# A change to a kernel

A Trainium2 kernel in Tile. Each change is traced through the code before it is run; then its result is given, and at the end why.

## The inputs

From the reference program:

~~~python
D_MODEL = 1024
BATCH = 1
SEQ = 128
DEPTH = 2
DEC_BATCH = 1
DEC_SEQ = 512
PAST_LEN = 128
GRID_W = 64
CONV_W = 512
N_HEADS = 8
HEAD_DIM = 64
ATTN_W = N_HEADS * HEAD_DIM
POOL_W = 512
POOL_SIZES = (2, 4, 8, 16)
POOL_GROUP = POOL_W // len(POOL_SIZES)
N_BRANCH = 3
BRANCH_W = 512
WIN_H_MAX = 8
WIN_W = 16
Q_BLK_W = 16
K_BAND_W = Q_BLK_W + WIN_W
CTX_Q_BLOCK = 128
D_FF = 2816
CONV_K = 3
EPS = 1e-6
IN_W = 3 * CONV_W + 3 * ATTN_W + POOL_W + N_BRANCH * D_MODEL
kernel_name = "hybrid_diffusion_prefix_trunk_step"
F32 = jnp.float32
_drawn_inputs = setup_inputs
def setup_inputs(seed: int = 0) -> dict:
    key = jax.random.key(seed)
    ks = jax.random.split(key, 24)
    nrm = jax.random.normal
    D = D_MODEL
    return {
        "x_prompt": nrm(ks[0], (BATCH, SEQ, D), F32),
        "x_sample": nrm(ks[1], (DEC_BATCH, DEC_SEQ, D), F32),
        "cache_kv": nrm(ks[2], (DEC_BATCH, DEPTH, 2, N_HEADS, PAST_LEN, HEAD_DIM), F32),
        "c": nrm(ks[3], (DEC_BATCH, D), F32),
        "c_ctx": nrm(ks[4], (D,), F32),
        "w_mod": nrm(ks[5], (DEPTH, D, 6 * D), F32) * (0.5 * D ** -0.5),
        "b_mod": nrm(ks[6], (DEPTH, 6 * D), F32) * 0.02,
        "g_norm1": 1.0 + 0.02 * nrm(ks[7], (DEPTH, D), F32),
        "g_norm2": 1.0 + 0.02 * nrm(ks[8], (DEPTH, D), F32),
        "w_in": nrm(ks[9], (DEPTH, D, IN_W), F32) * D ** -0.5,
        "conv_w": nrm(ks[10], (DEPTH, CONV_K, CONV_W), F32) * CONV_K ** -0.5,
        "rpb": nrm(ks[11], (DEPTH, N_HEADS, 2 * WIN_H_MAX - 1, 2 * WIN_W - 1), F32) * 0.1,
        "pool_w": nrm(ks[12], (DEPTH, len(POOL_SIZES), POOL_GROUP, POOL_GROUP), F32) * POOL_GROUP ** -0.5,
        "pool_scale": 1.0 + 0.02 * nrm(ks[13], (DEPTH, POOL_W), F32),
        "w_branch": nrm(ks[14], (DEPTH, N_BRANCH, BRANCH_W, D), F32) * BRANCH_W ** -0.5,
        "w_out": nrm(ks[15], (DEPTH, D, D), F32) * D ** -0.5,
        "ffn_w_up": nrm(ks[16], (DEPTH, D, 2 * D_FF), F32) * D ** -0.5,
        "ffn_conv": nrm(ks[17], (DEPTH, CONV_K, D_FF), F32) * CONV_K ** -0.5,
        "ffn_w_down": nrm(ks[18], (DEPTH, D_FF, D), F32) * D_FF ** -0.5,
        "g_final": 1.0 + 0.02 * nrm(ks[19], (D,), F32),
    }
def setup_inputs(seed=0):
    import zlib
    import numpy as np
    out = dict(_drawn_inputs(seed))
    spreads = {}
    factors = {'cache_kv': 3.418,
     'g_norm1': 2.813,
     'g_norm2': 6.731,
     'rpb': 23.856,
     'pool_scale': 8.0,
     'g_final': 8.174}
    for name, (base, spread) in spreads.items():
        noise = np.random.default_rng([zlib.crc32(name.encode()), seed]).standard_normal(out[name].shape)
        drawn = base * np.exp(spread * noise) if base else spread * noise
        out[name] = __import__('jax').numpy.asarray(drawn.astype(out[name].dtype))
    for name, factor in factors.items():
        out[name] = (out[name] * factor).astype(out[name].dtype)
    return out
~~~

## The kernel

This version passes the check below.

~~~python
from contextlib import ExitStack
import numpy as np
import concourse.bacc as bacc
import concourse.bass as bass
import concourse.tile as tile
from concourse import mybir
from concourse._compat import with_exitstack
from concourse.bass_utils import run_bass_kernel_spmd
F32 = mybir.dt.float32
F32R = mybir.dt.float32r
AF = mybir.ActivationFunctionType
ALU = mybir.AluOpType
P = 128
D = 1024
KD = D // P
L = 2
NLAT = 512
NCTX = 128
N = NLAT + NCTX
HALF = 320
HL = 256
HC = 64
DFF = 2816
KF = DFF // P
EPS = 1e-6
BIG = 1e30
BAND = (0, 8, 24, 32)
VAR = (0, 1, 1, 2)
NTMP = 8
NRAW = 3
NW = 2
NLEAD = 2
FTAGS = [("qk", 10)] * 10 + [("vm", 9)] * 9 + [("yc", 8)] * 3
VECN = {"b_mod": 48, "g1": 8, "g2": 8, "conv_w": 12, "ffn_conv": 66, "pool_scale": 4, "g_final": 8}
VEC = {}
NVEC = 0
for _name, _n in VECN.items():
    VEC[_name] = NVEC
    NVEC += _n * (1 if _name == "g_final" else 2)
PARTS = ((0, 11), (11, 22))
KSPLIT = (6, 5)
PADW = 644
LAT0, CTX0 = 1, 515
PPW = 672
PLAT0, PCTX0 = 8, 536
def halves(ap, n):
    return ap.rearrange("p (c n) -> p c n", c=2)
@with_exitstack
def hybrid_kernel(ctx: ExitStack, tc: tile.TileContext, a):
    nc = tc.nc
    const = ctx.enter_context(tc.tile_pool(name="const", bufs=1))
    wp = ctx.enter_context(tc.tile_pool(name="wp", bufs=1))
    act = ctx.enter_context(tc.tile_pool(name="act", bufs=1))
    sm = ctx.enter_context(tc.tile_pool(name="sm", bufs=3))
    psm = ctx.enter_context(tc.tile_pool(name="psm", bufs=3, space=bass.MemoryType.PSUM))
    pss = ctx.enter_context(tc.tile_pool(name="pss", bufs=2, space=bass.MemoryType.PSUM))
    dram = ctx.enter_context(tc.tile_pool(name="dram", bufs=1, space=bass.MemoryType.DRAM))
    ident = const.tile([P, P], F32, name="ident")
    nc.scalar.dma_start(ident, a["ident"])
    mask = const.tile([P, 3, 256], F32, name="mask")
    nc.scalar.dma_start(mask, a["mask"])
    ones = const.tile([P, 1], F32, name="ones")
    nc.vector.memset(ones, 1.0)
    bms = []
    for i in range(2):
        t = const.tile([P, 3, 384], F32, name=f"bm{i}")
        nc.gpsimd.memset(t[:, :, 256:384], 0.0)
        bms.append(t)
    vecs = const.tile([P, NVEC], F32, name="vecs")
    for name, n in VECN.items():
        for l in range(1 if name == "g_final" else L):
            o = VEC[name] + l * n
            nc.scalar.dma_start(vecs[:, o:o + n], a[name] if name == "g_final" else a[name][l])
    def vec(name, l, i, n=1):
        o = VEC[name] + l * VECN[name] + i
        return vecs[:, o:o + n]
    mod = [const.tile([P, 48, 2], F32, name=f"mod{l}") for l in range(L)]
    scale1 = [const.tile([P, 2, 8, 2], F32, name=f"scale1_{l}") for l in range(L)]
    xs = dram.tile([P, KD, N], F32, name="xs")
    count = [0]
    def uid(s):
        count[0] += 1
        return f"{s}_{count[0]}"
    def big(tag, bufs, dt=F32):
        return act.tile([P, N], dt, tag=tag, bufs=bufs, name=uid(tag))
    def tmp(dt=F32, width=N):
        t = act.tile([P, PPW], dt, tag="tmp", bufs=NTMP, name=uid("tmp"))
        return t[:, :width]
    def mmps():
        return psm.tile([P, 2, 512], F32, tag="mm", name=uid("mm"))
    def smps():
        return pss.tile([P, 512], F32, tag="ps", name=uid("ps"))
    def block(src, n=1024):
        raw = wp.tile([P, 1024], F32, tag="raw", bufs=NRAW, name=uid("raw"))
        nc.sync.dma_start(raw[:, :n], src)
        hi = wp.tile([P, 1024], F32R, tag="hi", bufs=NW, name=uid("hi"))
        lo = wp.tile([P, 1024], F32R, tag="lo", bufs=NW, name=uid("lo"))
        nc.scalar.copy(hi[:, :n], raw[:, :n])
        nc.vector.tensor_tensor(lo[:, :n], raw[:, :n], hi[:, :n].bitcast(F32), ALU.subtract)
        return hi, lo
    def cols(blk, k, w=P):
        return blk[0][:, k * w:(k + 1) * w], blk[1][:, k * w:(k + 1) * w]
    def gemm(ps, wts, xt, chunks=(0, 1)):
        n = len(wts)
        for k in range(n):
            (wh, wl), (xh, xl) = wts[k], xt[k]
            for c in chunks:
                nc.tensor.matmul(ps[:, c, :HALF], lhsT=wh, rhs=xh[:, c * HALF:(c + 1) * HALF],
                                 start=(k == 0), stop=False)
            for c in chunks:
                nc.tensor.matmul(ps[:, c, :HALF], lhsT=wh, rhs=xl[:, c * HALF:(c + 1) * HALF],
                                 start=False, stop=False)
            for c in chunks:
                nc.tensor.matmul(ps[:, c, :HALF], lhsT=wl, rhs=xh[:, c * HALF:(c + 1) * HALF],
                                 start=False, stop=(k == n - 1))
    def split(src, hi, lo):
        nc.scalar.copy(hi, src)
        nc.vector.tensor_tensor(lo, src, hi.bitcast(F32), ALU.subtract)
    def load_cond():
        out = []
        for name in ("c", "c_ctx"):
            ts = []
            for i in range(2):
                t = big("yc", 8)
                nc.sync.dma_start(t[:, :512], a[name][:, i * 512:(i + 1) * 512].to_broadcast([P, 512]))
                nc.scalar.activation(t[:, :512], t[:, :512], AF.Silu)
                ts.append(t)
            out.append(ts)
        return out
    def mod_block(l, i, cond):
        raw = wp.tile([P, 1024], F32, tag="raw", bufs=NRAW, name=uid("raw"))
        nc.sync.dma_start(raw, a["w_mod"][l, i])
        acc = sm.tile([P, 2, 2], F32, tag="macc", name=uid("macc"))
        scr = tmp(width=512)
        for s in range(2):
            for hf in range(2):
                nc.vector.scalar_tensor_tensor(
                    scr, raw[:, hf * 512:(hf + 1) * 512], 1.0, cond[s][hf][:, :512],
                    ALU.mult, ALU.mult, accum_out=acc[:, s, hf:hf + 1])
        nc.vector.scalar_tensor_tensor(
            mod[l][:, i, :], acc[:, :, 0], vec("b_mod", l, i), acc[:, :, 1], ALU.add, ALU.add)
    def mod_scale(l, which, k):
        i = (1, 4)[which] * 8 + k
        nc.vector.tensor_scalar(scale1[l][:, which, k, :], mod[l][:, i, :], 1.0,
                                vec(("g1", "g2")[which], l, k), ALU.add, ALU.mult)
    def rstd(x, c):
        sl = slice(c * HALF, (c + 1) * HALF)
        acc = None
        for k in range(KD):
            sq = act.tile([P, 384], F32, tag="s", bufs=4, name=uid("sq"))[:, :HALF]
            nc.scalar.activation(sq, x[k][:, sl], AF.Square)
            if acc is None:
                acc = sq
            else:
                nc.vector.tensor_tensor(acc, acc, sq, ALU.add)
        st = smps()
        blks = (0, 128, 192)
        for b, o in enumerate(blks):
            nc.tensor.matmul(st[:, b:b + 1], lhsT=acc[:, o:o + P], rhs=ones, start=True, stop=True)
        v = sm.tile([P, 3], F32, tag="rv", name=uid("rv"))
        r = sm.tile([P, 3], F32, tag="rr", name=uid("rr"))
        t = sm.tile([P, 3], F32, tag="rt", name=uid("rt"))
        nc.vector.tensor_scalar(v, st[:, :3], 1.0 / D, EPS, ALU.mult, ALU.add)
        nc.scalar.activation(t, v, AF.Sqrt)
        nc.vector.reciprocal(r, t)
        nc.vector.tensor_tensor(t, v, r, ALU.mult)
        nc.vector.tensor_tensor(t, t, r, ALU.mult)
        nc.vector.tensor_scalar(t, t, -0.5, 1.5, ALU.mult, ALU.add)
        nc.vector.tensor_tensor(r, r, t, ALU.mult)
        rb = smps()
        for b, (o, w) in enumerate(((0, 128), (128, 128), (256, 64))):
            nc.tensor.matmul(rb[:, o:o + w], lhsT=r[:, b:b + 1].to_broadcast([P, P]),
                             rhs=ident[:, P - w:], start=True, stop=True)
        return rb
    def norm_half(x, c, l, which, h, before=None):
        rb = rstd(x, c)
        for k in range(KD):
            if before is not None:
                before(k)
            t = act.tile([P, 384], F32, tag="s", bufs=4, name=uid("xr"))[:, :HALF]
            nc.vector.tensor_tensor(t, rb[:, :HALF], x[k][:, c * HALF:(c + 1) * HALF], ALU.mult)
            sh = mod[l][:, (0, 3)[which] * 8 + k, :]
            sc = scale1[l][:, which, k, :]
            for s, (o, w) in enumerate(((0, HL), (HL, HC))):
                if s == 1 or k % 2:
                    nc.vector.tensor_scalar(t[:, o:o + w], t[:, o:o + w], sc[:, s:s + 1], sh[:, s:s + 1],
                                            ALU.mult, ALU.add)
                else:
                    nc.scalar.activation(t[:, o:o + w], t[:, o:o + w], AF.Identity,
                                         bias=sh[:, s:s + 1], scale=sc[:, s:s + 1])
            hh, hl = h[k]
            split(t, hh[:, c * HALF:(c + 1) * HALF], hl[:, c * HALF:(c + 1) * HALF])
    def pair_tiles(n, tag, bufs):
        return [(big(tag, bufs, F32R), big(tag, bufs, F32R)) for _ in range(n)]
    def lat(t):
        return t.rearrange("p (c n) -> p c n", c=2)[:, :, 0:HL]
    def ctxv(t):
        return t.rearrange("p (c n) -> p c n", c=2)[:, :, HL:HALF]
    def h2(t, w):
        return t.rearrange("p (c n) -> p c n", c=2)
    def proj_in(l, i, h):
        blk = block(a["w_in"][l, i])
        ps = mmps()
        gemm(ps, [cols(blk, k) for k in range(KD)], h)
        return ps
    def leading(n, src, h, order=(0, 1)):
        blks = [block(src(i)) for i in range(n)]
        pss_ = [mmps() for _ in range(n)]
        for c in order:
            for b, p in zip(blks, pss_):
                gemm(p, [cols(b, k) for k in range(KD)], h, chunks=(c,))
        return pss_
    def padded():
        t = tmp(width=PADW)
        nc.gpsimd.memset(t[:, 0:1], 0.0)
        nc.gpsimd.memset(t[:, 513:515], 0.0)
        nc.gpsimd.memset(t[:, 643:644], 0.0)
        return t
    def pad_views(t):
        return (h2(t[:, LAT0:LAT0 + NLAT], HL), h2(t[:, CTX0:CTX0 + NCTX], HC))
    def dwconv(t, name, l, i, n):
        acc = tmp(width=PADW)
        w = [vec(name, l, j * n + i) for j in range(3)]
        inner = slice(1, PADW - 1)
        nc.scalar.activation(acc[:, inner], t[:, inner], AF.Copy, scale=w[1])
        nc.vector.scalar_tensor_tensor(acc[:, inner], t[:, 0:PADW - 2], w[0], acc[:, inner], ALU.mult, ALU.add)
        nc.vector.scalar_tensor_tensor(acc[:, inner], t[:, 2:PADW], w[2], acc[:, inner], ALU.mult, ALU.add)
        return acc
    def load_x(src):
        out = []
        for k in range(KD):
            t = big("mx", 8)
            nc.sync.dma_start(t, src[:, k, :])
            out.append(t)
        return out
    def qkv(l, h, more):
        qs, ks = [], []
        def evac_q(ps):
            q = big("qk", 10)
            blocked = q[:, 0:NLAT].rearrange("p (j r i) -> p r j i", j=4, i=16)
            for c in range(2):
                nc.scalar.activation(blocked[:, 4 * c:4 * c + 4],
                                     ps[:, c, 0:HL].rearrange("p (r j i) -> p r j i", j=4, i=16), AF.Copy, scale=-0.125)
            nc.scalar.activation(h2(q[:, NLAT:], HC), ps[:, :, HL:HALF], AF.Copy, scale=-0.125)
            qs.append(q)
        def evac_k(ps):
            t = len(ks)
            kt = big("qk", 10)
            nc.scalar.copy(h2(kt[:, :NLAT], HL), ps[:, :, 0:HL])
            nc.scalar.copy(h2(kt[:, NLAT:], HC), ps[:, :, HL:HALF])
            nc.sync.dma_start(a["o_k"][l, t * P:(t + 1) * P, :], kt[:, NLAT:])
            ks.append(kt)
        for p in leading(NLEAD, lambda i: a["w_in"][l, 12 + i], h):
            evac_q(p)
            more()
        for t in range(NLEAD, 4):
            evac_q(proj_in(l, 12 + t, h))
            more()
        for t in range(4):
            evac_k(proj_in(l, 16 + t, h))
            more()
        vps = [mmps() for _ in range(3)]
        for b in range(4):
            blk = block(a["w_v"][l, b])
            for i in range(5):
                o = vps[i // 2][:, i % 2, :]
                tok = slice(i * P, (i + 1) * P)
                for kk in range(2):
                    k = 2 * b + kk
                    wh, wl = cols(blk, kk, 512)
                    xh, xl = h[k]
                    nc.tensor.matmul(o, lhsT=xh[:, tok], rhs=wh, start=(k == 0), stop=False)
                    nc.tensor.matmul(o, lhsT=xh[:, tok], rhs=wl, start=False, stop=False)
                    nc.tensor.matmul(o, lhsT=xl[:, tok], rhs=wh, start=False, stop=(k == KD - 1))
        vn = []
        for i in range(5):
            t = big("mx", 8)
            (nc.scalar.copy if i % 2 else nc.vector.tensor_copy)(t[:, :512], vps[i // 2][:, i % 2, :])
            vn.append(t)
        vb = [[big("vm", 9) for _ in range(2)] for _ in range(4)]
        vc = big("vm", 9)
        nc.sync.dma_start(vc[0:64, :512], vn[2][0:64, :512])
        nc.sync.dma_start(vc[64:128, :512], vn[4][64:128, :512])
        place = ((0, 0), (0, 64), (1, 0), (1, 64), (2, 64), (3, 0), (3, 64), (4, 0))
        for j in range(4):
            for r in range(8):
                ti, po = place[r]
                po += BAND[j]
                nc.sync.dma_start(vb[j][r // 4][(r % 4) * 32:(r % 4) * 32 + 32, :512], vn[ti][po:po + 32, :512])
        nc.sync.dma_start(a["o_v"][l], vc[:, :512])
        return qs, ks, vb, vc
    def softmax(s_ps, w, bias):
        s = act.tile([P, 384], F32, tag="s", bufs=4, name=uid("s"))
        m = sm.tile([P, 1], F32, tag="m", name=uid("m"))
        z = sm.tile([P, 1], F32, tag="z", name=uid("z"))
        if bias is not None:
            nc.vector.tensor_tensor_reduce(s[:, :w], s_ps[:, :w], bias, 1.0, 3e38, ALU.add, ALU.min, accum_out=m)
            src = s[:, :w]
        else:
            nc.vector.tensor_reduce(m, s_ps[:, :w], axis=mybir.AxisListType.X, op=ALU.min)
            src = s_ps[:, :w]
        nc.scalar.activation(s[:, :w], src, AF.Exp, bias=m, scale=-1.0, accum_out=z)
        nc.vector.reciprocal(z, z)
        nc.vector.tensor_scalar(s[:, :w], s[:, :w], z, None, ALU.mult)
        return s
    def attention(l, qs, ks, vb, vc):
        kc = act.tile([P, 4, P], F32, tag="kc", bufs=1, name=uid("kc"))
        nc.sync.dma_start(kc, a["kc"][l])
        vca = act.tile([P, 512], F32, tag="vca", bufs=1, name=uid("vca"))
        nc.sync.dma_start(vca, a["vc"][l])
        ya = []
        for t in range(4):
            yt = tmp()
            for e in range(2):
                bm = bms[e]
                nc.sync.dma_start(bm[:, :, 0:256], a["bias"][l, 2 * t + e])
                nc.gpsimd.tensor_tensor(bm[:, :, 0:256], mask, bm[:, :, 0:256], ALU.subtract)
            for j in range(4):
                pt = act.tile([P, 3, 2, P], F32, tag="pt", bufs=2, name=uid("pt"))
                for e in range(2):
                    hs = slice(e * 64, e * 64 + 64)
                    sp = smps()
                    q = qs[t][hs, j * P:(j + 1) * P]
                    kb = ks[t][hs, 0:NLAT].rearrange("p (r w) -> p r w", w=64)[:, :, BAND[j]:BAND[j] + 32]
                    nc.tensor.matmul(sp[:, 0:256].rearrange("p (r c) -> p r c", c=32), lhsT=q, rhs=kb,
                                     start=True, stop=True)
                    nc.tensor.matmul(sp[:, 256:384], lhsT=q, rhs=kc[hs, t, :], start=True, stop=True)
                    s = softmax(sp, 384, bms[e][:, VAR[j], :])
                    tp = smps()
                    for b in range(3):
                        nc.tensor.transpose(tp[:, b * P:(b + 1) * P], s[:, b * P:(b + 1) * P], ident)
                    nc.scalar.copy(pt[:, :, e, :], tp[:, :384].rearrange("p (b q) -> p b q", b=3))
                y = smps()
                for b in range(3):
                    v = vb[j][b] if b < 2 else vca
                    nc.tensor.matmul(y[:, 0:256], lhsT=v[:, t * P:(t + 1) * P],
                                     rhs=pt[:, b].rearrange("p e q -> p (e q)"), start=(b == 0), stop=(b == 2))
                for e in range(2):
                    hs = slice(e * 64, e * 64 + 64)
                    nc.vector.tensor_copy(
                        yt[hs].rearrange("p (c n) -> p c n", c=2)[:, :, 0:HL]
                        .rearrange("p c (r w) -> p c r w", w=64)[:, :, :, 16 * j:16 * j + 16],
                        y[hs, e * P:(e + 1) * P].rearrange("p (c r i) -> p c r i", c=2, i=16))
            pt = act.tile([P, 3, 2, P], F32, tag="pt", bufs=2, name=uid("pt"))
            for e in range(2):
                hs = slice(e * 64, e * 64 + 64)
                sp = smps()
                nc.tensor.matmul(sp[:, 0:P], lhsT=qs[t][hs, NLAT:N], rhs=ks[t][hs, NLAT:N], start=True, stop=True)
                s = softmax(sp, P, None)
                tp = smps()
                nc.tensor.transpose(tp[:, 0:P], s[:, 0:P], ident)
                nc.scalar.copy(pt[:, 0, e, :], tp[:, 0:P])
            y = smps()
            nc.tensor.matmul(y[:, 0:256], lhsT=vc[:, t * P:(t + 1) * P],
                             rhs=pt[:, 0].rearrange("p e q -> p (e q)"), start=True, stop=True)
            for e in range(2):
                hs = slice(e * 64, e * 64 + 64)
                nc.vector.tensor_copy(ctxv(yt[hs]), h2(y[hs, e * P:(e + 1) * P], HC))
            yh, yl = big("qk", 10, F32R), big("qk", 10, F32R)
            split(yt, yh, yl)
            ya.append((yh, yl))
        return ya
    def short_conv(l, h):
        out = []
        for t in range(4):
            ps = proj_in(l, 4 + t, h)
            cg = tmp()
            nc.scalar.copy(h2(cg, HALF), ps[:, :, :HALF])
            ps = proj_in(l, 8 + t, h)
            pr = padded()
            for dst, src, g in zip(pad_views(pr), (ps[:, :, 0:HL], ps[:, :, HL:HALF]), (lat(cg), ctxv(cg))):
                nc.vector.tensor_tensor(dst, src, g, ALU.mult)
            cv = dwconv(pr, "conv_w", l, t, 4)
            ps = proj_in(l, t, h)
            y = tmp()
            for dst, src, g in zip((lat(y), ctxv(y)), (ps[:, :, 0:HL], ps[:, :, HL:HALF]), pad_views(cv)):
                nc.vector.tensor_tensor(dst, src, g, ALU.mult)
            yh, yl = big("yc", 8, F32R), big("yc", 8, F32R)
            split(y, yh, yl)
            out.append((yh, yl))
        return out
    def pooling(l, h):
        out = []
        pw = block(a["pool_w"][l], 512)
        for g in range(4):
            ps = proj_in(l, 24 + g, h)
            pz = tmp(width=PPW)
            nc.gpsimd.memset(pz[:, 0:PLAT0], 0.0)
            nc.gpsimd.memset(pz[:, PLAT0 + NLAT:PCTX0], 0.0)
            nc.gpsimd.memset(pz[:, PCTX0 + NCTX:PPW], 0.0)
            nc.scalar.copy(h2(pz[:, PLAT0:PLAT0 + NLAT], HL), ps[:, :, 0:HL])
            nc.scalar.copy(h2(pz[:, PCTX0:PCTX0 + NCTX], HC), ps[:, :, HL:HALF])
            s, y = tmp(width=PPW), tmp(width=PPW)
            src, step, width = pz, 1, PPW
            for _ in range(g + 1):
                width -= step
                nc.vector.tensor_tensor(s[:, :width], src[:, :width], src[:, step:step + width], ALU.add)
                src, step, s, y = s, step * 2, y, s
            s, y = y, s[:, :N]
            cn = tmp()
            nc.sync.dma_start(cn, a["inv_cnt"][g])
            half = step // 2
            for v, o, n in ((lat, PLAT0, NLAT), (ctxv, PCTX0, NCTX)):
                nc.vector.tensor_tensor(v(y), h2(s[:, o - half:o - half + n], n // 2), v(cn), ALU.mult)
                nc.vector.tensor_tensor(v(y), v(y), h2(pz[:, o:o + n], n // 2), ALU.subtract)
            dh, dl = tmp(F32R), tmp(F32R)
            split(y, dh, dl)
            ps = mmps()
            gemm(ps, [cols(pw, g)], [(dh, dl)])
            nc.scalar.activation(h2(y, HALF), ps[:, :, :HALF], AF.Copy, scale=vec("pool_scale", l, g))
            yh, yl = big("yc", 8, F32R), big("yc", 8, F32R)
            split(y, yh, yl)
            out.append((yh, yl))
        return out
    def branch(l, b, h, ys, merged, last=False):
        parts = []
        for mp in range(4):
            blk = block(a["w_branch"][l, b, mp])
            for mi in range(2):
                m = 2 * mp + mi
                ps = proj_in(l, 28 + 8 * b + m, h)
                g = tmp()
                nc.scalar.activation(h2(g, HALF), ps[:, :, :HALF], AF.Sigmoid)
                ps = mmps()
                gemm(ps, [cols(blk, mi * 4 + k) for k in range(4)], ys)
                if b == 0:
                    merged.append(big("mx", 8))
                    nc.vector.tensor_tensor(h2(merged[m], HALF), ps[:, :, :HALF], h2(g, HALF), ALU.mult)
                else:
                    nc.vector.tensor_tensor(h2(g, HALF), ps[:, :, :HALF], h2(g, HALF), ALU.mult)
                    nc.vector.tensor_tensor(merged[m], merged[m], g, ALU.add)
                if last:
                    hi, lo = big("yc", 8, F32R), big("vm", 9, F32R)
                    split(merged[m], hi, lo)
                    parts.append((hi, lo))
        return parts
    def residual(l, x, ps, m, part, chunks=(0, 1)):
        gt = mod[l][:, part * 8 + m, :]
        lo, hi = chunks[0], chunks[-1] + 1
        xv = h2(x[m], HALF)[:, lo:hi]
        for s, sl in enumerate((slice(0, HL), slice(HL, HALF))):
            nc.vector.scalar_tensor_tensor(xv[:, :, sl], ps[:, lo:hi, sl], gt[:, s:s + 1], xv[:, :, sl],
                                           ALU.mult, ALU.add)
    def project(l, x, get, part, xt, n_last):
        for m in range(KD - n_last):
            ps = mmps()
            gemm(ps, get(m), xt)
            residual(l, x, ps, m, part)
        if n_last:
            ms = range(KD - n_last, KD)
            blks = {m: get(m) for m in ms}
            pp = {m: mmps() for m in ms}
            for c in range(2):
                for m in ms:
                    gemm(pp[m], blks[m], xt, chunks=(c,))
                    residual(l, x, pp[m], m, part, chunks=(c,))
    def feed_forward(l, x, h, todo):
        lead = leading(NLEAD, lambda i: a["w_up"][l, i], h)
        cond = load_cond()
        for f0, f1 in PARTS:
            gs = []
            for f in range(f0, f1):
                if f < NLEAD:
                    ps = lead[f]
                else:
                    blk = block(a["w_up"][l, f])
                    ps = mmps()
                    gemm(ps, [cols(blk, k) for k in range(KD)], h)
                u = padded()
                for dst, src in zip(pad_views(u), (ps[:, :, 0:HL], ps[:, :, HL:HALF])):
                    nc.scalar.copy(dst, src)
                cv = dwconv(u, "ffn_conv", l, f, KF)
                nc.scalar.activation(cv[:, 1:PADW - 1], cv[:, 1:PADW - 1], AF.Gelu_apprx_tanh)
                blk = block(a["w_up"][l, KF + f])
                ps = mmps()
                gemm(ps, [cols(blk, k) for k in range(KD)], h)
                y = tmp()
                for dst, src, g in zip((lat(y), ctxv(y)), (ps[:, :, 0:HL], ps[:, :, HL:HALF]), pad_views(cv)):
                    nc.vector.tensor_tensor(dst, src, g, ALU.mult)
                i = 2 * (f - f0)
                gh, gl = big(*FTAGS[i], F32R), big(*FTAGS[i + 1], F32R)
                split(y, gh, gl)
                gs.append((gh, gl))
                for _ in range(3):
                    if todo:
                        todo.pop(0)(cond)
            def wdown(m):
                out = []
                k0 = f0
                for n in KSPLIT:
                    blk = block(a["w_down"][l, m, :, k0 * P:(k0 + n) * P], n * P)
                    out += [cols(blk, k) for k in range(n)]
                    k0 += n
                return out
            project(l, x, wdown, 5, gs, 1 if f1 == KF else 0)
    def mods(l, idx):
        def do(i):
            def go(cond):
                mod_block(l, i, cond)
                if i // 8 in (1, 4):
                    mod_scale(l, i // 32, i % 8)
            return go
        return [do(i) for i in idx]
    def layer(l, x):
        h = pair_tiles(KD, "h", 16)
        todo = []
        cond = None
        if l == 0:
            cond = load_cond()
            start = mods(0, [8 * p + k for k in range(KD) for p in (1, 0)])
            def before(k):
                for f in start[2 * k:2 * k + 2]:
                    f(cond)
            norm_half(x, 0, l, 0, h, before)
            todo = mods(0, range(16, 40))
        else:
            norm_half(x, 0, l, 0, h)
        norm_half(x, 1, l, 0, h)
        if l:
            for k in range(KD):
                nc.sync.dma_start(xs[:, k, :], x[k])
        def more():
            for _ in range(3):
                if todo:
                    todo.pop(0)(cond)
        qs, ks, vb, vc = qkv(l, h, more)
        assert not todo
        ya = attention(l, qs, ks, vb, vc)
        merged = []
        branch(l, 0, h, short_conv(l, h), merged)
        branch(l, 2, h, pooling(l, h), merged)
        mh = branch(l, 1, h, ya, merged, last=True)
        x = load_x(xs if l else a["x"])
        def wout(m):
            blk = block(a["w_out"][l, m])
            return [cols(blk, k) for k in range(KD)]
        project(l, x, wout, 2, mh, NLEAD)
        h = pair_tiles(KD, "h", 16)
        for c in range(2):
            norm_half(x, c, l, 1, h)
        todo = mods(l, range(40, 48)) if l == 0 else []
        if l + 1 < L:
            todo += mods(l + 1, range(48))
        feed_forward(l, x, h, todo)
        assert not todo
        return x
    x = load_x(a["x"])
    for l in range(L):
        x = layer(l, x)
    for c in range(2):
        rb = rstd(x, c)
        for k in range(KD):
            t = act.tile([P, 384], F32, tag="s", bufs=4, name=uid("y"))[:, :HALF]
            nc.vector.scalar_tensor_tensor(t, x[k][:, c * HALF:(c + 1) * HALF], vec("g_final", 0, k), rb[:, :HALF],
                                           ALU.mult, ALU.mult)
            nc.sync.dma_start(a["o_y"][:, k, c * HALF:(c + 1) * HALF], t)
def _blocks(w, n):
    lead, (k, m) = w.shape[:-2], w.shape[-2:]
    w = w.reshape(lead + (k // P, P, m // n, n))
    i = len(lead)
    w = w.transpose(tuple(range(i)) + (i + 2, i + 1, i, i + 3))
    return w.reshape(lead + (m // n, P, k // P * n))
def _vector(v):
    return v.reshape(v.shape[0], -1, P).transpose(0, 2, 1)
def _taps(w):
    return w.reshape(L, 3, -1, P).transpose(0, 3, 1, 2).reshape(L, P, -1)
def _tokens(lat, ctx):
    both = np.concatenate([lat.reshape(2, HL, D), ctx.reshape(2, HC, D)], axis=1).reshape(N, D)
    return both.T.reshape(KD, P, N).transpose(1, 0, 2)
def _window_index():
    j = np.array([0, 1, 3])
    cs = np.clip(j * 16 - 8, 0, 32)
    qc = j[:, None] * 16 + np.arange(16)
    kc = cs[:, None] + np.arange(32)
    start = np.clip(qc - 8, 0, 48)
    valid = (kc[:, None, :] >= start[:, :, None]) & (kc[:, None, :] < start[:, :, None] + 16)
    dc = np.clip(kc[:, None, :] - qc[:, :, None] + 15, 0, 30)
    dr = np.arange(8)[None, :] - np.arange(8)[:, None] + 7
    shape = (8, 16, 3, 8, 32)
    dr = np.broadcast_to(dr[:, None, None, :, None], shape)
    dc = np.broadcast_to(dc.transpose(1, 0, 2)[None, :, :, None, :], shape)
    valid = np.broadcast_to(valid.transpose(1, 0, 2)[None, :, :, None, :], shape)
    return dr.reshape(P, 3, 256), dc.reshape(P, 3, 256), np.where(valid, 0.0, BIG).astype(np.float32).reshape(P, 3, 256)
def _inv_counts():
    out = np.zeros((4, N), np.float32)
    for g, w in enumerate((2, 4, 8, 16)):
        cnt = []
        for n in (NLAT, NCTX):
            t = np.arange(n)
            cnt.append(np.clip(t - w // 2 + w, 0, n) - np.clip(t - w // 2, 0, n))
        inv = [(np.float32(1) / c.astype(np.float32)).reshape(2, -1) for c in cnt]
        out[g] = np.concatenate(inv, axis=1).reshape(N)
    return np.broadcast_to(out[:, None, :], (4, P, N))
def kernel(x_prompt, x_sample, cache_kv, c, c_ctx, w_mod, b_mod, g_norm1, g_norm2, w_in, conv_w, rpb, pool_w,
           pool_scale, w_branch, w_out, ffn_w_up, ffn_conv, ffn_w_down, g_final):
    x_prompt, x_sample, cache_kv, rpb, w_branch = (np.asarray(t) for t in (x_prompt, x_sample, cache_kv, rpb, w_branch))
    w_in = np.asarray(w_in)
    dr, dc, mask = _window_index()
    v0 = 3 * 512 + 2 * 512
    ins = {
        "x": _tokens(x_sample[0], x_prompt[0]),
        "c": np.asarray(c).reshape(1, D),
        "c_ctx": np.asarray(c_ctx).reshape(1, D),
        "w_mod": np.asarray(w_mod).transpose(0, 2, 1).reshape(L, 48, P, D),
        "b_mod": _vector(np.asarray(b_mod)),
        "g1": _vector(np.asarray(g_norm1)),
        "g2": _vector(np.asarray(g_norm2)),
        "conv_w": _taps(np.asarray(conv_w)),
        "ffn_conv": _taps(np.asarray(ffn_conv)),
        "pool_scale": _vector(np.asarray(pool_scale)),
        "g_final": _vector(np.asarray(g_final).reshape(1, D))[0],
        "w_in": _blocks(w_in, P),
        "w_v": w_in[:, :, v0:v0 + 512].reshape(L, 4, 2, P, 512).transpose(0, 1, 3, 2, 4).reshape(L, 4, P, 1024),
        "w_branch": _blocks(w_branch, P).reshape(L, 3, 4, 2, P, 512).transpose(0, 1, 2, 4, 3, 5).reshape(L, 3, 4, P, 1024),
        "w_out": _blocks(np.asarray(w_out), P),
        "w_up": _blocks(np.asarray(ffn_w_up), P),
        "w_down": _blocks(np.asarray(ffn_w_down), P),
        "pool_w": np.asarray(pool_w).transpose(0, 2, 1, 3).reshape(L, P, 512),
        "kc": cache_kv[0, :, 0].transpose(0, 1, 3, 2).reshape(L, 4, P, P).transpose(0, 2, 1, 3),
        "vc": cache_kv[0, :, 1].transpose(0, 2, 1, 3).reshape(L, P, 512),
        "bias": rpb[:, :, dr, dc],
        "mask": mask,
        "inv_cnt": _inv_counts(),
        "ident": np.eye(P, dtype=np.float32),
    }
    outs = {"o_y": (P, KD, N), "o_k": (L, 512, P), "o_v": (L, P, 512)}
    nc = bacc.Bacc("TRN2", target_bir_lowering=False, num_devices=1)
    arrays, aps = {}, {}
    for name, v in ins.items():
        v = np.ascontiguousarray(v)
        arrays["in_" + name] = v
        aps[name] = nc.dram_tensor("in_" + name, v.shape, mybir.dt.from_np(v.dtype), kind="ExternalInput").ap()
    for name, shape in outs.items():
        aps[name] = nc.dram_tensor(name, shape, F32, kind="ExternalOutput").ap()
    with tile.TileContext(nc) as tc:
        hybrid_kernel(tc, aps)
    r = run_bass_kernel_spmd(nc, [arrays], core_ids=[0]).results[0]
    y = r["o_y"].transpose(2, 1, 0).reshape(2, HALF, D)
    y_sample = np.ascontiguousarray(y[:, :HL]).reshape(1, NLAT, D)
    y_prompt = np.ascontiguousarray(y[:, HL:]).reshape(1, NCTX, D)
    k = r["o_k"].reshape(L, 8, 64, NCTX).transpose(0, 1, 3, 2)
    v = r["o_v"].reshape(L, NCTX, 8, 64).transpose(0, 2, 1, 3)
    kv = np.ascontiguousarray(np.stack([k, v], axis=1))[None]
    return y_prompt, y_sample, kv
~~~

## The check

Each version is built for the chip and then run in the instruction-level simulator with its race detector on. The run must end, and the outputs must be finite and agree with the reference within bounds. A version can fail by a data race, a semaphore race, a deadlock, NaN or inf, wrong values, a read of memory that it has not written, or a refusal by the build. The simulator fills memory that was never written with NaN and refuses most reads of bytes that still belong to an earlier tile. Tile gives a tile its slot at its first write; tiles of one tag take their slots in the order in which the code first writes them, while other ready work may be reordered; a deadlock over slots is found when the kernel is built.

## Change 1, to the kernel above

~~~diff
--- before.py
+++ after.py
@@ -26,7 +26,7 @@
 BIG = 1e30
 BAND = (0, 8, 24, 32)
 VAR = (0, 1, 1, 2)
-NTMP = 8
+NTMP = 5
 NRAW = 3
 NW = 2
 NLEAD = 2
@@ -127,16 +127,19 @@
                 ts.append(t)
             out.append(ts)
         return out
-    def mod_block(l, i, cond):
-        raw = wp.tile([P, 1024], F32, tag="raw", bufs=NRAW, name=uid("raw"))
-        nc.sync.dma_start(raw, a["w_mod"][l, i])
+    def mod_block(l, i, cond, first):
         acc = sm.tile([P, 2, 2], F32, tag="macc", name=uid("macc"))
-        scr = tmp(width=512)
-        for s in range(2):
-            for hf in range(2):
-                nc.vector.scalar_tensor_tensor(
-                    scr, raw[:, hf * 512:(hf + 1) * 512], 1.0, cond[s][hf][:, :512],
-                    ALU.mult, ALU.mult, accum_out=acc[:, s, hf:hf + 1])
+        for hf in range(2):
+            if first:
+                raw = big("vm", 9)
+            else:
+                raw = act.tile([P, 768], F32, tag="pt", bufs=2, name=uid("mraw"))
+            raw = raw[:, :512]
+            nc.sync.dma_start(raw, a["w_mod"][l, i, :, hf * 512:(hf + 1) * 512])
+            for s in range(2):
+                scr = big("yt", 1)
+                nc.vector.scalar_tensor_tensor(scr[:, :512], raw, 1.0, cond[s][hf][:, :512],
+                                               ALU.mult, ALU.mult, accum_out=acc[:, s, hf:hf + 1])
         nc.vector.scalar_tensor_tensor(
             mod[l][:, i, :], acc[:, :, 0], vec("b_mod", l, i), acc[:, :, 1], ALU.add, ALU.add)
     def mod_scale(l, which, k):
@@ -233,7 +236,7 @@
             nc.sync.dma_start(t, src[:, k, :])
             out.append(t)
         return out
-    def qkv(l, h, more):
+    def qkv(l, h):
         qs, ks = [], []
         def evac_q(ps):
             q = big("qk", 10)
@@ -252,13 +255,10 @@
             ks.append(kt)
         for p in leading(NLEAD, lambda i: a["w_in"][l, 12 + i], h):
             evac_q(p)
-            more()
         for t in range(NLEAD, 4):
             evac_q(proj_in(l, 12 + t, h))
-            more()
         for t in range(4):
             evac_k(proj_in(l, 16 + t, h))
-            more()
         vps = [mmps() for _ in range(3)]
         for b in range(4):
             blk = block(a["w_v"][l, b])
@@ -310,13 +310,13 @@
         nc.sync.dma_start(vca, a["vc"][l])
         ya = []
         for t in range(4):
-            yt = tmp()
+            yt = big("yt", 1)
             for e in range(2):
                 bm = bms[e]
                 nc.sync.dma_start(bm[:, :, 0:256], a["bias"][l, 2 * t + e])
                 nc.gpsimd.tensor_tensor(bm[:, :, 0:256], mask, bm[:, :, 0:256], ALU.subtract)
             for j in range(4):
-                pt = act.tile([P, 3, 2, P], F32, tag="pt", bufs=2, name=uid("pt"))
+                pt = act.tile([P, 768], F32, tag="pt", bufs=2, name=uid("pt")).rearrange("p (b e q) -> p b e q", b=3, e=2)
                 for e in range(2):
                     hs = slice(e * 64, e * 64 + 64)
                     sp = smps()
@@ -341,7 +341,7 @@
                         yt[hs].rearrange("p (c n) -> p c n", c=2)[:, :, 0:HL]
                         .rearrange("p c (r w) -> p c r w", w=64)[:, :, :, 16 * j:16 * j + 16],
                         y[hs, e * P:(e + 1) * P].rearrange("p (c r i) -> p c r i", c=2, i=16))
-            pt = act.tile([P, 3, 2, P], F32, tag="pt", bufs=2, name=uid("pt"))
+            pt = act.tile([P, 768], F32, tag="pt", bufs=2, name=uid("pt")).rearrange("p (b e q) -> p b e q", b=3, e=2)
             for e in range(2):
                 hs = slice(e * 64, e * 64 + 64)
                 sp = smps()
@@ -403,12 +403,12 @@
             for v, o, n in ((lat, PLAT0, NLAT), (ctxv, PCTX0, NCTX)):
                 nc.vector.tensor_tensor(v(y), h2(s[:, o - half:o - half + n], n // 2), v(cn), ALU.mult)
                 nc.vector.tensor_tensor(v(y), v(y), h2(pz[:, o:o + n], n // 2), ALU.subtract)
-            dh, dl = tmp(F32R), tmp(F32R)
+            dh, dl = big("g", 2, F32R), big("g", 2, F32R)
             split(y, dh, dl)
             ps = mmps()
             gemm(ps, [cols(pw, g)], [(dh, dl)])
             nc.scalar.activation(h2(y, HALF), ps[:, :, :HALF], AF.Copy, scale=vec("pool_scale", l, g))
-            yh, yl = big("yc", 8, F32R), big("yc", 8, F32R)
+            yh, yl = big("vm", 9, F32R), big("vm", 9, F32R)
             split(y, yh, yl)
             out.append((yh, yl))
         return out
@@ -419,7 +419,7 @@
             for mi in range(2):
                 m = 2 * mp + mi
                 ps = proj_in(l, 28 + 8 * b + m, h)
-                g = tmp()
+                g = big("g", 2)
                 nc.scalar.activation(h2(g, HALF), ps[:, :, :HALF], AF.Sigmoid)
                 ps = mmps()
                 gemm(ps, [cols(blk, mi * 4 + k) for k in range(4)], ys)
@@ -456,7 +456,7 @@
                     residual(l, x, pp[m], m, part, chunks=(c,))
     def feed_forward(l, x, h, todo):
         lead = leading(NLEAD, lambda i: a["w_up"][l, i], h)
-        cond = load_cond()
+        cond = load_cond() if any(todo) else None
         for f0, f1 in PARTS:
             gs = []
             for f in range(f0, f1):
@@ -481,9 +481,6 @@
                 gh, gl = big(*FTAGS[i], F32R), big(*FTAGS[i + 1], F32R)
                 split(y, gh, gl)
                 gs.append((gh, gl))
-                for _ in range(3):
-                    if todo:
-                        todo.pop(0)(cond)
             def wdown(m):
                 out = []
                 k0 = f0
@@ -492,11 +489,13 @@
                     out += [cols(blk, k) for k in range(n)]
                     k0 += n
                 return out
+            for f in todo[f1 == KF]:
+                f(cond)
             project(l, x, wdown, 5, gs, 1 if f1 == KF else 0)
-    def mods(l, idx):
+    def mods(l, idx, first=False):
         def do(i):
             def go(cond):
-                mod_block(l, i, cond)
+                mod_block(l, i, cond, first)
                 if i // 8 in (1, 4):
                     mod_scale(l, i // 32, i % 8)
             return go
@@ -507,7 +506,7 @@
         cond = None
         if l == 0:
             cond = load_cond()
-            start = mods(0, [8 * p + k for k in range(KD) for p in (1, 0)])
+            start = mods(0, [8 * p + k for k in range(KD) for p in (1, 0)], True)
             def before(k):
                 for f in start[2 * k:2 * k + 2]:
                     f(cond)
@@ -519,16 +518,15 @@
         if l:
             for k in range(KD):
                 nc.sync.dma_start(xs[:, k, :], x[k])
-        def more():
-            for _ in range(3):
-                if todo:
-                    todo.pop(0)(cond)
-        qs, ks, vb, vc = qkv(l, h, more)
-        assert not todo
+        qs, ks, vb, vc = qkv(l, h)
+        for f in todo:
+            f(cond)
         ya = attention(l, qs, ks, vb, vc)
         merged = []
-        branch(l, 0, h, short_conv(l, h), merged)
-        branch(l, 2, h, pooling(l, h), merged)
+        yc = short_conv(l, h)
+        yp = pooling(l, h)
+        branch(l, 0, h, yc, merged)
+        branch(l, 2, h, yp, merged)
         mh = branch(l, 1, h, ya, merged, last=True)
         x = load_x(xs if l else a["x"])
         def wout(m):
@@ -538,11 +536,8 @@
         h = pair_tiles(KD, "h", 16)
         for c in range(2):
             norm_half(x, c, l, 1, h)
-        todo = mods(l, range(40, 48)) if l == 0 else []
-        if l + 1 < L:
-            todo += mods(l + 1, range(48))
+        todo = (mods(0, range(40, 48)) if l == 0 else [], mods(l + 1, range(48)) if l + 1 < L else [])
         feed_forward(l, x, h, todo)
-        assert not todo
         return x
     x = load_x(a["x"])
     for l in range(L):
~~~

### Trace

1. The diff in order.
 - `NTMP` goes 8 to 5.
 - `mod_block` drops the `raw` tag and `tmp` scratch. It loads each 512-column half into `vm` (first) or `pt` (`[P, 768]`), and scratches in a new tag `yt`, one slot.
 - `qkv` loses `more`.
 - Attention's `yt` moves to tag `yt`, and `pt` becomes `[P, 768]` with a 4-D view.
 - Pooling puts `dh, dl` in a new tag `g` (2 slots) and its result pairs in `vm` instead of `yc`.
 - `branch` puts its gate in `g`.
 - `feed_forward` loads `cond` conditionally and runs `todo[f1 == KF]` before each `project`.
 - `layer` runs the pending modulations after `qkv`, and runs `short_conv` and `pooling` before branches 0 and 2.

2. Space. `tmp` drops three slots of 672 × 4 = 2688 bytes, so 8064 bytes go. `yt` adds 2560 and `g` adds 5120, in all 7680. `pt` stays at 3072 bytes per slot. The sum shrinks by 384 bytes per partition. PSUM tags are untouched: 3 × 2 banks plus 2.

3. Do five `tmp` slots suffice?
 - `short_conv` needs `cg`, `pr`, the accumulator `cv` and `y`: four, and `cg` dies at the product into `pr`.
 - The feed-forward needs `u`, `cv`, `y`: three.
 - Pooling needs `pz`, `s`, `y`, `cn`: four, since `dh, dl` have left. For g=0 one trip writes only the first of the pair; the swap then makes `y` the second, first written by the product with `cn`. For g=3 both are written in trips 1 and 2. Either way four are live.
 - The old attention `yt`, branch `g` and modulation scratch have left the tag.
 A fifth slot remains as slack, so a later first write never needs a tile that an earlier iteration still holds.

4. Tag `vm`, nine slots, in code order.
 - In layer 0 the `start` list gives 16 blocks × 2 halves through `raw = big("vm", 9)`. Each half is dead after two reads, and all precede `qkv`.
 - `qkv` then takes eight `vb` and one `vc`: nine, live through attention. Could a modulation ask for `vm` meanwhile? The list run after `qkv` is `mods(0, range(16, 40))` with `first=False`, hence `pt`.
 - Pooling first writes its eight after attention's last read of `vc` and `vb`.
 - Branch 2 reads them; `branch(l, 1, ..., last=True)` then writes eight `lo` tiles. By the first of these branch 2's matmuls come earlier in code, so at most one free slot plus released ones serve it with no circular wait.
 - `FTAGS` uses nine per part, after `project(l, x, wout, ...)` has read the `lo` tiles.

5. Tag `yc`, eight slots.
 - Layer 0's `cond` holds four until the loop `for f in todo: f(cond)` after `qkv`; nothing asks for `yc` between.
 - `short_conv` takes eight, and branch 0 frees them. Pooling stands between and would have needed eight more, but its line now reads `big("vm", 9, F32R)`.
 - Branch 1 takes eight `hi`, freed by `wout`.
 - In the feed-forward `cond` holds four and part 0 takes three, indices 19 to 21: seven. Part 1 needs three more while `cond` still lives. One slot is free, and part 0's three are released by its `project`, which stands earlier in the code. Part 1's modulations then finish `cond`.
 No request depends on a release that lies behind it.

6. Tags `pt` and `yt`. Modulations use `pt` before attention or inside the feed-forward, never between a `pt` allocation of attention and its last read. Is one `yt` slot a cycle? The two scratches per half are each written and dropped by one VectorE instruction. In attention `yt` of t lives from the first `tensor_copy` to `split(yt, yh, yl)`; the next t's copies come after it in code. That costs overlap only. VectorE to VectorE reuse does not rest on the pipeline drain, which the Trainium skill's VectorE page calls no data-visibility fence; Tile inserts the dependency through slot release and tracked access.

7. Tag `g`. Pooling holds two, both read by the `gemm` that follows. Next g, or the first gate of branch 0, takes them later. A branch holds one per m, read last by the add into `merged[m]`, so two overlap.

8. The `pt` view. "p (b e q) -> p b e q" with b=3, e=2 gives q=128, 3·2·128 = 768. `pt[:, :, e, :]` writes the same addresses as before, and `pt[:, b]` is a contiguous 256 for the matmul. The context case writes `pt[:, 0, e, :]` for both e before reading `pt[:, 0]`. The partition stays dim 0, as the skill's SBUF page requires. Modulation reads just the 512 columns that its DMA wrote.

9. Modulation values. For hf, s over 0,1 the four `acc[:, s, hf:hf + 1]` columns are all written before the sum of `acc[:, :, 0]`, `b_mod` and `acc[:, :, 1]`. The half `hf` is paired with `cond[s][hf]`, as before. The source slice `a["w_mod"][l, i, :, ...]` fits (L, 48, P, D).

10. Producers before readers.
 - Blocks 0 to 15 come through `before(k)`: pair 2k, 2k+1 gives scale 8+k and shift k ahead of their reads.
 - Blocks 16 to 39 run before attention; the first reads are `project(..., 2, ...)` and the second norm, and `mod_scale(l, i // 32, i % 8)` gives 1 for 32 to 39.
 - Blocks 40 to 47 are `todo[False]` in part 0, before `project(..., 5, ...)`.
 - Layer 1's 48 are `todo[True]` in part 1, before layer 1 starts.
 - In layer 1 both lists are empty, `any(todo)` is false, `cond` is None and never called.

11. Weight tiles, `NW = 2`. `pw` is held across four `proj_in` calls, one other block at a time: two. A branch holds `blk` plus one `proj_in`. `wdown` builds two, consumed together. Running `short_conv` and `pooling` before branch 0 leaves `pw` dead before `w_branch` loads. `merged` still begins at b == 0, and the order of additions 0, 2, 1 is kept. `h` stays live to branch 1, and its 16 slots are not asked for earlier. `qk` holds eight tiles of q and k plus two new, with q, k of t released per t.

12. Operands. `dh, dl` are float32r tiles written by `scalar.copy` and a VectorE subtract, as the other splits are. GpSimd gets no PSUM operand. The gate is now a whole tile of 640, matching `merged[m]`.

13. The riskiest access is pooling's reuse of `vm` while `yc` stays full, closed by the position of `pooling` after attention and by `branch(l, 2, ...)` preceding the `lo` tiles. Nothing traced leads to a failure; the forecast is a pass.

Verdict before the run: it passes the check (chance of passing: 91 in 100).

### Result

The version passed the check.

## Why change 1 passed

A near version read memory that it had not written, or went out of bounds:

~~~text
RuntimeError: Attempt to read data for sbuf tensor mod0_99 (id: 12) accessed memory that's uninitialized
~~~

From that version to this one:

~~~diff
--- before.py
+++ after.py
@@ -457,5 +457,5 @@
     def feed_forward(l, x, h, todo):
         lead = leading(NLEAD, lambda i: a["w_up"][l, i], h)
-        cond = load_cond() if todo else None
+        cond = load_cond() if any(todo) else None
         for f0, f1 in PARTS:
             gs = []
@@ -490,7 +490,6 @@
                     k0 += n
                 return out
-            if f1 == KF:
-                for f in todo:
-                    f(cond)
+            for f in todo[f1 == KF]:
+                f(cond)
             project(l, x, wdown, 5, gs, 1 if f1 == KF else 0)
     def mods(l, idx, first=False):
@@ -538,7 +537,5 @@
         for c in range(2):
             norm_half(x, c, l, 1, h)
-        todo = mods(l, range(40, 48)) if l == 0 else []
-        if l + 1 < L:
-            todo += mods(l + 1, range(48))
+        todo = (mods(0, range(40, 48)) if l == 0 else [], mods(l + 1, range(48)) if l + 1 < L else [])
         feed_forward(l, x, h, todo)
         return x
~~~

The place most easily broken is the order of the last modulation blocks against their reader. In layer 0's feed-forward, `project(l, x, wdown, 5, ...)` calls `residual`, which reads `mod[l][:, part * 8 + m, :]`, blocks 40 to 47 of `mod0`, and it runs at the end of both parts.

The passing version splits the work into two lists and runs `for f in todo[f1 == KF]` just before `project`. In part 0 the index is False, so `mods(0, range(40, 48))` writes those eight blocks first. Layer 1's 48 blocks follow in part 1, before layer 1 reads them.

The near version kept one list and ran it only under `if f1 == KF`. Part 0's `project` then stood in the code before any write of blocks 40 to 47. The message names `mod0_99` as uninitialized. It prints no columns, but both versions write blocks 0 to 39 of `mod0` before this feed-forward, so blocks 40 to 47 are the only ones left unwritten.

The kernel before the change was safe because each of part 0's 11 trips popped three entries, so 33 of 56 ran before its `project`, the eight of layer 0 first.

The rule comes from the code and the message: a tile's write must precede its first read in the code, since dependency tracking cannot order a read after a write that the code places later.

The trace in hindsight. The forecast was right. Step 10 decided it: "Blocks 40 to 47 are `todo[False]` in part 0", ahead of part 0's `project`.

One step overclaims. Step 3 says a later first write "never needs a tile that an earlier iteration still holds". `short_conv` asks for four tiles per trip from five slots, so the sixth request, trip 2's `pr`, takes the slot of trip 1's `cg` and waits if that is still in use. The wait leads backwards in code order, so no cycle follows. Step 7 is loose too: it has each branch gate "read last by the add into `merged[m]`", but at `b == 0` the last read is the product that writes `merged[m]`, and in the other branches the add reads it; the slot count is unchanged.

Step 13 named the `vm` reuse as riskiest; the near version's failure was at the order settled in step 10. The pass settles the build doubts over slots and space; a chip run is not run.

To carry over. When interleaved work is gathered into a batch inside a loop that runs more than once, check for each item that the batch's trip comes no later than the first trip that reads its result, not merely before the loop ends.
